# A change to a kernel

A Trainium2 kernel in raw Bass. Each change is traced through the code before it is run; then its result is given, and at the end why.

## The inputs

From the reference program:

~~~python
D_MODEL = 2048
BATCH = 1
SEQ = 256
DEPTH = 1
N_MEM = 256
EPS = 1e-6
CONV_WIDTH = D_MODEL
CONV_K = 31
GLA_HEADS = 4
GLA_DK = D_MODEL // 2
GLA_DV = D_MODEL
GLA_DKH = GLA_DK // GLA_HEADS
GLA_DVH = GLA_DV // GLA_HEADS
GLA_RANK = 16
GLA_TAU = 16.0
CHUNK = 64
MEM_HEADS = 4
MEM_HD = 128
MEM_WIDTH = MEM_HEADS * MEM_HD
N_BRANCH = 3
SPLIT_SIZES = [
    CONV_WIDTH,
    CONV_WIDTH,
    CONV_WIDTH,
    GLA_DK,
    GLA_DK,
    GLA_DV,
    GLA_DV,
    GLA_RANK,
    MEM_WIDTH,
    MEM_WIDTH,
    N_BRANCH * D_MODEL,
]
SPLITS = [int(s) for s in np.cumsum(SPLIT_SIZES)[:-1]]
D_IN = int(sum(SPLIT_SIZES))
_first_inputs = first_inputs
_narrow_inputs = first_inputs
N_HEADS = 16
HEAD_DIM = 128
N_KV_HEADS = 4
KV_REP = N_HEADS // N_KV_HEADS
D_ATTN = N_HEADS * HEAD_DIM
D_KV = N_KV_HEADS * HEAD_DIM
IDX_HEADS = 8
IDX_DIM = 64
TOPK_MAX = 256
Q_BLOCK = 128
SGU_CHUNK = 128
SGU_GROUPS = 16
D_SGU = D_MODEL
SGU_GROUP_DIM = D_SGU // SGU_GROUPS
D_FF = 4 * D_MODEL
def setup_inputs(seed=0):
    out = dict(first_inputs(seed))
    for name, value in second_inputs(seed + 1).items():
        if name != "x":
            out[name + "_2"] = value
    for name, value in third_inputs(seed + 2).items():
        if name != "x":
            out[name + "_3"] = value
    return out
def setup_inputs(seed=0):
    import zlib
    import numpy as np
    out = dict(_drawn_inputs(seed))
    spreads = {}
    factors = {}
    for name, (base, spread) in spreads.items():
        noise = np.random.default_rng([zlib.crc32(name.encode()), seed]).standard_normal(out[name].shape)
        drawn = base * np.exp(spread * noise) if base else spread * noise
        out[name] = __import__('jax').numpy.asarray(drawn.astype(out[name].dtype))
    for name, factor in factors.items():
        out[name] = (out[name] * factor).astype(out[name].dtype)
    return out
~~~

## The kernel

This version passes the check below. Parts that the changes do not touch are left out, as marked.

~~~python
from contextlib import ExitStack
import numpy as np
import concourse.bass as bass
from concourse import mybir
F32 = mybir.dt.float32
F32R = mybir.dt.float32r
ACT = mybir.ActivationFunctionType
ALU = mybir.AluOpType
AX = mybir.AxisListType
P = 128
T = 256
TT = T // P
D = 2048
DC = D // P
EPS = 1e-6
GLA_HEADS, GLA_LEVELS = 4, 7
# ... lines 17 to 22 left out
    def add(name, units, kc=DC, cols=256):
# ... lines 24 to 33 left out
        for part, c in FF_ORDER:
# ... lines 35 to 50 left out
    _n += _c
NVEC = _n
class Stage:
# ... lines 54 to 59 stand in the diff
    split_by = {}
    gains = []
def by_quarter(end, groups):
    return [end - groups + -(-(q + 1) * groups // 4) for q in range(4)]
def build(nc, ins, out, blocks):
    plan = stream_plan(blocks)
    units = [(name, u, kc, cols) for name, n, kc, cols in plan for u in range(n)]
    with ExitStack() as ctx:
        def sb(name, shape):
            return ctx.enter_context(nc.sbuf_tensor(name, shape, F32))
        def sem(name):
            return ctx.enter_context(nc.semaphore(name))
        def twin(name, shape):
            at = -(-nc.sbuf_base // 32) * 32
            return sb(name, shape), nc.alloc_sbuf_tensor_at(name + "_r", shape, F32R, offset=at)
# ... lines 75 to 81 stand in the diff
        vecs = sb("vecs", [P, NVEC])
        ones = sb("ones", [P, P])
        ident = sb("ident", [P, P])
        stat = sb("stat", [P, 4, T])
        small = sb("small", [P, 64])
        psg = ctx.enter_context(nc.psum_tensor("ps_gemm", [P, 4, 512], F32))
        psa = ctx.enter_context(nc.psum_tensor("ps_aux", [P, 4, 512], F32))
# ... lines 89 to 95 stand in the diff
        hi_used = sem("w_hi_used")
        quarters_done = sem("quarters_done")
        split_in = sem("split_in")
        split_hi = sem("split_hi")
        split_done = sem("split_done")
# ... lines 101 to 106 stand in the diff
        gains_in = sem("gains_in")
        st = Stage()
        st.gains, st.split_by = [], {}
        flow = []
        tables_at = -(-nc.sbuf_base // 32) * 32
        class Tables:
            def __init__(s):
                s.at = tables_at
            def sb(s, name, shape):
                at, s.at = s.at, s.at + -(-4 * int(np.prod(shape[1:])) // 32) * 32
                return nc.alloc_sbuf_tensor_at(name, shape, F32, offset=at)
        class stage:
            def __init__(s):
                s.programs = {}
# ... lines 121 to 163 left out
        def prefetch(sp, g0, n):
            g, end = g0 + 2, min(g0 + n + 2, len(units))
            while g < end:
# ... lines 167 to 170 left out
                if pairs >= 2:
                    u0 = units[g][1]
                    with sp.Fori(0, pairs, 1) as i:
                        for j in range(2):
                            for h in range(2):
                                sp.wait_ge(quarters_done, 8 * i + (4 * (g + j) + 2 * h - 6))
# ... lines 177 to 179 left out
                for _ in range(run):
                    for h in range(2):
                        sp.wait_ge(quarters_done, 4 * g + 2 * h - 6)
# ... lines 183 to 187 left out
        def round_weights(act, i2, g, q):
            slot, part, size, n = quarter_of(g, q)
            act.wait_ge(w_ready[slot], 8 * i2 + 16 * (g // 2 + 1))
            if n >= 2:
                act.wait_ge(hi_used, 4 * i2 + (n - 1))
                act.wait_ge(lo_ready, 4 * i2 + (n - 1))
            nc.scalar.activation(w_hi[q % 2][:, 0:size], ring[slot][:, part], ACT.Copy).then_inc(hi_ready, 1)
        def rest_of_weights(dve, i2, g, q):
# ... lines 196 to 228 stand in the diff
                    pe.wait_ge(bank_free, i2 + (g0 + j + 1))
                for q in quarters:
                    ring_slot, part, _, n = quarter_of(g0 + j, q)
                    whi, wlo = w_hi[q % 2], ring_lo[ring_slot][:, part]
                    def sweep(passes, first, last):
                        for c in range(TT if natural else cols // cw):
                            bank = psg[:, 2 * slot + c, :]
                            for k in range(kc // 4):
                                kk = q * (kc // 4) + k
                                for m, (w, r) in enumerate(passes):
                                    start = first and q == 0 and k == 0 and m == 0
                                    stop = last and q == 3 and k == kc // 4 - 1
                                    if natural:
                                        mm = nc.tensor.matmul(bank[:, 0:cols], r[:, kk, c * P:(c + 1) * P],
                                                              w[:, k * cols:(k + 1) * cols], start=start, stop=stop)
                                    else:
# ... lines 245 to 263 stand in the diff
                st.unit += s.n
                s.rhs, s.kind, s.dst, s.src, s.bias, s.scale, s.natural, s.at = rhs, kind, dst, src, bias, scale, natural, at
                s.after, s.rows, s.step = after, rows, step
                s.before = before
# ... lines 268 to 273 stand in the diff
                s.split0 = st.splits
                s.fresh = by_quarter(*st.split_by[after if type(after) is str else "last"]) if after else None
                if feeds and len(feeds[2]) == 2:
                    st.gains.append(feeds[2])
                if split or feeds:
                    st.splits += s.n
                    st.split_by[name] = st.split_by["last"] = (st.splits, s.n)
                s.sums, s.sq0, s.added0 = sums, norm_base[0], st.added
                if sums is not None:
                    st.added += s.n + 1
                    norm_base[0] += s.n
                    norm_base[1] += 1
                if kind not in ACT_ONLY + DVE_ONLY:
                    st.gated += s.n
                if kind in ("silu_mul", "gate_add", "mul_add", "relu2"):
                    st.mids += s.n
# ... lines 290 to 303 stand in the diff
                    assert looped % 2 == 0
                    with pe.Fori(peeled // 2, s.n // 2, 1) as i:
# ... lines 306 to 315 left out
            def feed_gain(s, c):
                return small[:, bass.ds(c, 1)] if len(s.feeds[2]) == 2 else vec(s.feeds[2][0], c)
            def chunks(s, buf, i2, j):
# ... lines 319 to 325 stand in the diff
                if s.natural:
                    d = s.dst[:, :, bass.ds(i2 * 256 + (j * 256 + s.at), 256)]
                elif s.kind not in ("copy_small", "copy_twice"):
                    d = s.chunks(s.dst, i2, j)
                else:
# ... lines 331 to 349 stand in the diff
            def dve_unit(s, dve, u):
# ... lines 351 to 359 stand in the diff
                    nc.scalar.activation(s.chunks(s.split[0], i2, j), s.chunks(s.dst, i2, j), ACT.Copy).then_inc(split_hi, 1)
                if s.feeds:
                    act.wait_ge(bank_free, i2 + (s.g0 + j + 3))
                    for c in range(2):
                        x, hi = (b[:, bass.ds(2 * i2 + (2 * j + c), 1), :].rearrange("p a t -> p (a t)") for b in (s.dst, s.feeds[0]))
                        a = nc.scalar.activation(hi, x, ACT.Identity, scale=s.feed_gain(2 * i2 + (2 * j + c)))
                    a.then_inc(split_hi, 1)
                if s.sums is not None:
                    act.wait_ge(bank_free, i2 + (s.g0 + j + 3))
                    nc.scalar.activation(s.chunks(s.sums, i2, j), s.chunks(s.dst, i2, j), ACT.Square).then_inc(sq_ready, 1)
            def dve_split(s, dve, i2, j):
                if s.split:
                    dve.wait_ge(split_hi, i2 + (s.split0 + j + 1))
                    hi, lo = (s.chunks(x, i2, j) for x in s.split)
                    nc.vector.tensor_tensor(lo, s.chunks(s.dst, i2, j), hi.bitcast(F32), ALU.subtract).then_inc(split_done, 1)
                if s.feeds:
                    dve.wait_ge(split_hi, i2 + (s.split0 + j + 1))
                    for c in range(2):
                        x, hi, lo = (b[:, bass.ds(2 * i2 + (2 * j + c), 1), :].rearrange("p a t -> p (a t)") for b in (s.dst, *s.feeds[0:2]))
                        a = nc.vector.scalar_tensor_tensor(out=lo, in0=x, scalar=s.feed_gain(2 * i2 + (2 * j + c)), in1=hi.bitcast(F32), op0=ALU.mult, op1=ALU.subtract)
                    a.then_inc(split_done, 1)
                if s.sums is not None:
                    total = stat[:, 0:2, :]
                    dve.wait_ge(sq_ready, i2 + (s.sq0 + j + 1))
                    dve.wait_ge(squares_added, i2 + (s.added0 + j + 1))
                    if s.gain:
                        for c in range(2):
                            k = 2 * i2 + (2 * j + c)
                            nc.vector.scalar_tensor_tensor(out=stat[:, 2 + c, :], in0=s.sums[:, bass.ds(k, 1), :].rearrange("p a t -> p (a t)"),
# ... lines 389 to 398 stand in the diff
                    nc.scalar.activation(d, ps, ACT.Copy, scale=s.scale).then_inc(bank_free, 1)
                    return
                if s.kind == "copy_small":
                    nc.scalar.activation(s.dst, psg[0:s.dst.shape[0], 2 * slot, 0:T], ACT.Copy).then_inc(bank_free, 1)
                    return
                if s.kind == "copy_twice":
# ... lines 405 to 407 left out
                    a.then_inc(bank_free, 1)
                    return
                if s.kind in ("sig", "bias"):
                    for c in range(2):
                        o = s.dst[:, bass.ds(2 * i2 + (2 * j + c + s.at), 1), :].rearrange("p a t -> p (a t)")
                        a = nc.scalar.activation(o, ps[:, c, :], ACT.Sigmoid if s.kind == "sig" else ACT.Identity,
                                                 bias=vec(s.bias[0], 2 * i2 + (2 * j + c + s.bias[1])) if s.bias else 0.0)
                    a.then_inc(bank_free, 1)
# ... lines 416 to 418 left out
                act.wait_ge(bank_free, i2 + (s.g0 + j + 1))
                if s.kind in ("gate_set", "gate_add") and s.bias:
                    for c in range(2):
                        a = nc.scalar.activation(tmp[slot][:, c, :], ps[:, c, :], ACT.Sigmoid,
                                                 bias=vec(s.bias[0], 2 * i2 + (2 * j + c + s.bias[1])))
# ... lines 424 to 427 left out
            def dve(s, dve):
                if s.feeds and len(s.feeds[2]) == 2:
                    g, h = (vecs[:, VEC_AT[x]:VEC_AT[x] + DC] for x in s.feeds[2])
                    nc.vector.tensor_tensor(small[:, 0:DC], g, h, ALU.mult).then_inc(gains_in, 1)
                    dve.wait_ge(gains_in, st.gains.index(s.feeds[2]) + 1)
                if s.sums is not None:
                    if s.gain:
                        g = vecs[:, VEC_AT[s.gain]:VEC_AT[s.gain] + DC]
                        nc.vector.tensor_tensor(small[:, 40:40 + DC], g, g, ALU.mult)
                        nc.vector.memset(stat[:, 2:4, :], 0.0)
# ... lines 438 to 459 stand in the diff
                                                           in1=o, op0=ALU.add, op1=ALU.mult)
# ... lines 461 to 467 stand in the diff
                    return
                if s.written:
# ... lines 470 to 472 left out
                if s.kind == "sig_mul":
                    last = nc.vector.tensor_tensor(d, t, d, ALU.mult)
                elif s.kind == "silu":
                    last = nc.vector.tensor_tensor(d, ps, t, ALU.mult)
                elif s.kind == "relu2":
                    nc.vector.tensor_tensor(tmp2[slot][:, :, :], t, t, ALU.mult).then_inc(dve_mid, 1)
                    dve.wait_ge(dve_mid, i2 + (s.mid0 + j + 1))
                    last = nc.vector.tensor_tensor(d, tmp2[slot][:, :, :], by_token(2), ALU.mult)
                elif s.kind == "gate_set":
                    last = nc.vector.tensor_tensor(d, t, s.src[:, bass.ds(2 * i2 + 2 * j, 2), :], ALU.mult)
                else:
# ... lines 484 to 489 left out
                    last = nc.vector.tensor_tensor(d, tmp2[slot][:, :, :], d,
# ... lines 491 to 493 left out
            def __init__(s, *args, dve_body=None, loads=(), pre=None, dve_pre=None, loads_after=None, sp_first=None, ahead=None):
                s.sp_first, s.ahead = sp_first, ahead
                s.prods = [Prod(*a[0], **a[1]) for a in args]
                s.dve_body, s.loads, s.pre, s.dve_pre = dve_body, loads, pre, dve_pre
                s.loads_after = loads_after
                if loads:
                    (s.loaded,) = stage_sems("loaded")
# ... lines 501 to 543 left out
        def products(*args, **kw):
            run = Run(*args, **kw)
            with stage() as block:
                @block.sync
                def _(sp):
                    run.sp(sp)
                @block.tensor
                def _(pe):
                    run.pe(pe)
                @block.scalar
                def _(act):
                    run.act(act)
                @block.vector
                def _(dve):
                    run.dve(dve)
            return run
        class Split:
            def __init__(s, groups, make, raw, hi, lo):
                s.groups, s.make, s.raw, s.hi, s.lo = groups, make, raw, hi, lo
                s.made0, s.split0 = st.made, st.splits
                st.made += groups
                st.splits += groups
                st.split_by["last"] = (st.splits, groups)
# ... lines 567 to 577 left out
        def G(*a, **k):
            return (a, k)
# ... lines 580 to 599 left out
        def rms(dve, link, sums, roots, n, ps=None, out=None):
# ... lines 601 to 609 left out
        def make_split(src, dst, n, gain, split, pick=lambda c: stat[:, 3, :]):
# ... lines 611 to 736 left out
        def first_product(lead, then, gain, src, split, sums, factors, opening=None, mid=None, loads=(), dve_body=None):
# ... lines 738 to 750 left out
                (spilled,) = stage_sems("spilled")
# ... lines 752 to 847 left out
            def __init__(s, x, squares, split, gain):
                s.x, s.squares, s.split, s.gain = x, squares, split, gain
                s.x_in = stage_sems(*[f"x_in{q}" for q in range(4)])
                s.vecs_in, s.consts = stage_sems("vecs_in", "consts_in")
                st.splits += 4
                st.split_by["last"] = (st.splits, 4)
                norm_base[0] += 4
# ... lines 855 to 891 left out
        def last_norm(src, gain, dst, add=None, add_in=None):
# ... lines 893 to 1070 left out
        S = arena
        H = pair(1, 0)
        state = {"x": ins["x_t"]}
        def enter(gain, then, **kw):
            split = (arena_r[1], arena_r[0])
            (name, _, _), lead = then[0][0], dict(then[0][1])
            if st.unit == 0:
                opening = Opening(S[0], S[7], (arena_r[4], arena_r[8]), gain)
                first = G(name, pair(4, 8), "scaled", after=True, **lead)
                return first_product(first, then[1:], gain, S[0], split, None, lambda c: vcol(gain, c), opening=opening, **kw)
            src, gain1, feeds, sums = state["left"]
            spill = nc.dram_tensor(f"residual_{gain}", (P, DC, T), F32, kind="Internal").ap()
            state["x"] = spill
            first = G(name, pair(*feeds), "scaled", after=True, **lead)
            return first_product(first, then[1:], gain, src, split, sums, lambda c: small[:, c:c + 1], mid=(spill, S[8], gain1), **kw)
        def block_1(own):
# ... lines 1087 to 1090 left out
            U, CV = S[3], S[5]
# ... lines 1092 to 1106 left out
            def first_taps(dve, prods):
                (conv_b,) = prods
                dve.wait_ge(bank_free, conv_b.g0 + 2)
                for u in range(2):
                    conv_b.dve_unit(dve, u)
                dve.wait_ge(bank_free, conv_b.g0 + 2 + 2)
# ... lines 1113 to 1118 left out
            def other_taps(dve, prods):
                g0, rounds = prods[0].g0, DC // 4 - 1
                dve.wait_ge(bank_free, g0 + 2)
                n = 4 * sum(p.n for p in prods) // rounds
                with dve.Fori(0, rounds, 1) as r:
# ... lines 1124 to 1130 stand in the diff
                              G("gla_v", H, "copy", dst=Vn, natural=True), G("gate0", H, "sig", dst=Y, bias=("b_gate", 0)), dve_body=other_taps,
                              loads=(("level_masks", masks[:, :, :]), ("w_alpha2", wal2)))
            quarter = lambda buf: (lambda q: buf[:, 4 * q:4 * q + 4, :])
            gated = Split(4, lambda dve, q: nc.vector.tensor_tensor(quarter(CV)(q), quarter(CV)(q), quarter(U)(q), ALU.mult),
# ... lines 1135 to 1150 stand in the diff
                return mm
# ... lines 1152 to 1162 stand in the diff
            B, LA = S[4], S[3]
            def z_pe(pe):
                pe.wait_ge(tables.loaded, 32)
                pe.wait_ge(bank_free, alpha.g0 + 3)
                for c in range(8):
                    mm = nc.tensor.matmul(psa[:, c // 2, (c % 2) * T:(c % 2 + 1) * T], wal2[:, c * P:(c + 1) * P],
                                          alpha_t, start=True, stop=True)
                mm.then_inc(z_done, 1)
            def z_act(act, n):
# ... lines 1172 to 1174 left out
                if n == 13:
                    act.wait_ge(z_log, 1)
                    nc.scalar.activation(LA[:, 8:16, :], LA[:, 0:8, :], ACT.Ln, bias=1.0).then_inc(z_log, 1)
# ... lines 1178 to 1198 left out
                    v.tensor_tensor_scan(B[:, c, :], LA[:, c, :], LA[:, c, :], 0.0, ALU.add, ALU.bypass).then_inc(decays_in, 1)
            return z_pe, z_act, z_dve
        def gla_output(O, CV, M, o_used, top_done):
# ... lines 1202 to 1208 stand in the diff
            n = 4
            mean = psa[:, 0:2, :].rearrange("p b (k t) -> p (b k) t", k=2)
            with stage() as block:
# ... lines 1212 to 1331 left out
        def gated_linear_attention(QK, Vn, masks, stt, tables, decays_in):
# ... lines 1333 to 1342 left out
            with stage() as block:
# ... lines 1344 to 1454 left out
                def _(pe):
# ... lines 1456 to 1459 left out
                    for h in range(GLA_HEADS):
# ... lines 1461 to 1485 left out
                        for c in range(4):
                            if c > 1:
                                pe.wait_ge(o_used, 4 * h + c - 1)
                            col, bank = (4 * h + c) * P, psa[:, 1 + 2 * (c % 2), :]
                            nc.tensor.matmul(bank[:, 0:T], Vn[:, 0, col:col + P], stt[:, 0, :], start=True, stop=False)
                            nc.tensor.matmul(bank[:, P:T], Vn[:, 1, col:col + P], stt[:, 1, P:T], start=False, stop=True).then_inc(o_done, 1)
# ... lines 1492 to 1500 left out
        def rwkv(own):
            sb = own.sb
            RK, VD, LW, AA = S[2], S[3], S[4], S[5]
            spill_g = nc.dram_tensor("gate_rwkv_spill", (P, DC, T), F32, kind="Internal").ap()
            blk = sb("head_ones", [P, P])
            masks64 = sb("chunk_masks", [P, 2, 2, CH])
# ... lines 1507 to 1513 stand in the diff
            TS, KK, W2 = S[8], VD[:, 8:16, :], S[7][0:96, :, :].rearrange("p c t -> p (c t)")
            side = Prod("gate_rwkv", H, "sig", dst=S[6])
            steps, tanh_in, tanh_out, low_done, low_used, kk_in, kk_squared, kk_sums, kk_root = stage_sems(
# ... lines 1517 to 1519 left out
            with stage() as block:
                @block.sync
                def _(sp):
                    side.sp(sp)
                    for q in range(4):
                        sp.wait_ge(bank_free, side.g0 + 2 * q + 4)
# ... lines 1526 to 2201 left out
        def mla(own):
            QA, QN, RO = S[2], S[5], S[6]
# ... lines 2204 to 2209 left out
            def rotated(dve, prods):
# ... lines 2211 to 2230 left out
                dve.wait_ge(bank_free, q_nope.g0 + 2)
# ... lines 2232 to 2240 left out
            def qk(h, ps):
                half = slice(64 * (h % 2), 64 * (h % 2) + 64)
                for t in range(TT):
                    tk = slice(t * P, (t + 1) * P)
                    terms = [(QN[:, h, tk], QN[:, 8 + h, :]), (RO[half, h // 2, tk], QA[half, 8, :])]
                    for n, (left, right) in enumerate(terms if t == 0 else terms[::-1]):
                        mm = nc.tensor.matmul(ps[:, t * T:(t + 1) * T], left, right, start=n == 0, stop=n == 1)
                return mm
# ... lines 2249 to 2258 stand in the diff
        def block_2(own):
            tri = own.sb("causal_t", [P, P])
            w_out = sparse_attention(own, tri)
            X = S[6]
            steps = []
# ... lines 2264 to 2273 stand in the diff
        def feed_forward(w_out, steps):
            _, b_sums, _, _, _, _ = norm_base
# ... lines 2276 to 2323 left out
        def sparse_attention(own, tri):
            sb = own.sb
            Q, KI, V4 = S[2], S[3], S[3]
            wi = sb("index_weights", [P, TT, IH])
            onehot = flat(S[7][0:RB], 8, 10)
            rel = sb("rel_bias_sb", [RB, NH])
            exch = sb("exchange", [P, P])
# ... lines 2331 to 2338 stand in the diff
            RBs = [S[5], S[6]]
            RBv = [r[:, 0:12, :].rearrange("p c t -> p (c t)").rearrange("p (h z) -> p h z", h=8) for r in RBs]
            scratch = nc.dram_tensor("bias_scratch", (NH, 512), F32, kind="Internal").ap()
            pe_b, act_b, dma_b = stage_sems("bias_done", "bias_copied", "bias_moved")
            idx_done, relu_done, steps, scaled = stage_sems("index_done", "relu_done", "dve_steps", "scaled")
            keys_in, weights_turned = stage_sems("index_keys_in", "index_weights_turned")
            RL = S[7][:, 0:2, :]
            SC = S[7][:, 2:4, :]
            WK = S[7][:, 4:6, :]
# ... lines 2348 to 2457 left out
            U, VS = S[4], S[7]
# ... lines 2459 to 2468 left out
            def chunks(n):
                x, p = gelus[n]
                return x[:, 2 * p:2 * p + 2, :]
# ... lines 2472 to 2528 left out
            def loads(sp, qk_done):
# ... lines 2530 to 2535 left out
                act_first=act_first, dve_between=dve_between, loads=loads, table=(dma_b, 48))
            gate_a.written = oc_done
# ... lines 2538 to 2544 stand in the diff
                def _(sp):
                    sp.wait_ge(qk_done, NH)
                    sp.wait_ge(spilled, 64)
                    sp.dma_start(X[:, :, :], residual).then_inc(x_in, 16)
# ... lines 2549 to 2551 left out
                def _(pe):
                    def mixes(a):
                        if a == 0:
                            pe.wait_ge(mix_in, 3)
                        for g in range(a, min(a + 2, 16)):
                            ps = psa[:, g % 4, :]
# ... lines 2558 to 2561 left out
                            nc.tensor.matmul(ps[:, T:T + P], ones[:, :], ws[:, g, :], start=True, stop=True).then_inc(mix, 1)
# ... lines 2563 to 2623 left out
        for n, part in ((1, block_1), (2, block_2), (3, block_3)):
# ... lines 2625 to 2629 left out
def to_units(w, cols=256):
# ... lines 2631 to 2642 left out
    at = 0
# ... lines 2644 to 2656 left out
    cols = []
# ... lines 2658 to 2668 left out
    for name, lo, hi in (("sa_q", 0, 2048), ("sa_k", 2048, 2560), ("sa_v", 2560, 3072), ("sa_qi", 3072, 3584),
                         ("sgu_u", 3656, 5704), ("sgu_v", 5704, 7752), ("gate_a", 7752, 9800), ("gate_b", 9800, 11848)):
# ... lines 2671 to 2681 left out
    for name, lo, hi in (("rwkv_rk", 1088, 3136), ("rwkv_v", 3136, 4160), ("z_mla", 4544, 5568), ("z_rwkv", 5568, 6592),
                         ("gate_mla", 6592, 8640), ("gate_rwkv", 8640, 10688), ("mla_qkv_a", 0, 1024)):
# ... lines 2684 to 2720 left out
    for d, (after, before) in enumerate(((row < col, row > col), (row > col, row < col))):
# ... lines 2722 to 2733 left out
def kernel(**inputs):
# ... lines 2735 to 2738 left out
    ins = {k: nc.dram_tensor("in_" + k, v.shape, F32, kind="ExternalInput").ap() for k, v in arrays.items()}
# ... lines 2740 to 2744 left out
~~~

## The check

Each version is built for the chip and then run in the instruction-level simulator with its race detector on. The run must end, and the outputs must be finite and agree with the reference within bounds. A version can fail by a data race, a semaphore race, a deadlock, NaN or inf, wrong values, a read of memory that it has not written, or a refusal by the build. The simulator fills memory that was never written with NaN and refuses most reads of bytes that still belong to an earlier tile.

## Change 1, to the kernel above

~~~diff
--- before.py
+++ after.py
@@ -54,6 +54,8 @@
     unit = 0
     gated = 0
     mids = 0
+    halves = 0
+    totals = 0
     made = 0
     added = 0
     splits = 0
@@ -75,7 +77,10 @@
         HALF = DC * 256 // 2
         ring, ring_lo = zip(*[twin(f"ring{i}", [P, HALF]) for i in range(4)])
         w_hi = [ctx.enter_context(nc.sbuf_tensor(f"w_hi{i}", [P, HALF // 2], F32R)) for i in range(2)]
-        arena, arena_r = zip(*[twin(f"arena{i}", [P, DC, T]) for i in range(9)])
+        arenas_at = -(-nc.sbuf_base // 32) * 32
+        arena = [sb(f"arena{i}", [P, DC, T]) for i in range(9)]
+        arenas_r = nc.alloc_sbuf_tensor_at("arena_r", [P, 9, DC, T], F32R, offset=arenas_at)
+        arena_r = [arenas_r[:, i, :, :] for i in range(9)]
         Y, Tm = arena[2:4]
         tmp = [sb(f"act_tmp{i}", [P, 2, T]) for i in range(2)]
         tmp2 = [sb(f"dve_tmp{i}", [P, 2, T]) for i in range(2)]
@@ -89,7 +94,7 @@
         def vec(name, c):
             return vecs[:, bass.ds(c + VEC_AT[name], 1)]
         def pair(hi, lo, a=0, b=DC):
-            return arena_r[hi][:, a:b, :], arena_r[lo][:, a:b, :]
+            return arena_r[hi][:, a:b, :], arena_r[lo][:, a:b, :], arenas_r[:, min(hi, lo):max(hi, lo) + 1:abs(hi - lo), a:b, :], int(hi < lo)
         w_ready = [sem(f"w_ready{i}") for i in range(4)]
         hi_ready = sem("w_hi_ready")
         lo_ready = sem("w_lo_ready")
@@ -101,6 +106,8 @@
         bank_free = sem("bank_free")
         act_ready = sem("act_ready")
         dve_mid = sem("dve_mid")
+        half_copied = sem("half_copied")
+        totalled = sem("totalled")
         const_in = sem("const_in")
         out_done = sem("out_done")
         squares_added = sem("squares_added")
@@ -196,33 +203,36 @@
             slot, part, size, n = quarter_of(g, q)
             dve.wait_ge(hi_ready, 4 * i2 + (n + 1))
             nc.vector.tensor_tensor(ring_lo[slot][:, part], ring[slot][:, part], w_hi[q % 2][:, 0:size].bitcast(F32), ALU.subtract).then_inc(lo_ready, 1)
-        def unit_work(eng, quarter, g0, i2, j, epilogue, split):
+        def unit_work(eng, quarter, g0, i2, j, epilogue, split, late):
             more = g0 + j + 1 + (i2 if type(i2) is int else 0) < len(units)
             at, g = (0, g0 + j + i2) if type(i2) is int else (i2, g0 + j)
             quarter(eng, at, g, 2)
             quarter(eng, at, g, 3)
             if more:
                 quarter(eng, at, g + 1, 0)
-            epilogue(i2, j)
+            if not late:
+                epilogue(i2, j)
             if more:
                 quarter(eng, at, g + 1, 1)
+            if late:
+                epilogue(i2, j)
             split(i2, j)
-        def all_units(eng, quarter, g0, n, epilogue, split):
+        def all_units(eng, quarter, g0, n, epilogue, split, late=False):
             other = g0 + n >= len(units) or units[g0 + n][2:] != units[g0][2:]
             looped = n - 2 if other else n
             if looped >= 4:
                 assert n % 2 == 0
                 with eng.Fori(0, looped // 2, 1) as i:
                     for j in range(2):
-                        unit_work(eng, quarter, g0, 2 * i, j, epilogue, split)
+                        unit_work(eng, quarter, g0, 2 * i, j, epilogue, split, late)
             else:
                 looped = 0
             for u in range(looped, n):
-                unit_work(eng, quarter, g0, u - u % 2, u % 2, epilogue, split)
-        def pe_body(pe, g0, rhs, natural, fresh=None):
+                unit_work(eng, quarter, g0, u - u % 2, u % 2, epilogue, split, late)
+        def pe_body(pe, g0, rhs, natural, fresh=None, wide=False):
             name, _, kc, cols = units[g0]
             cw = 96 if cols == 192 else min(cols, P)
-            r_hi, r_lo = rhs
+            r_hi, r_lo, r_both, rest_half = rhs
             def body(i2, j, quarters=range(4)):
                 slot = (g0 + j) % 2
                 if 0 in quarters:
@@ -245,19 +255,30 @@
                                         mm = nc.tensor.matmul(bank[0:cw, 0:T], w[:, k * cols + c * cw:k * cols + (c + 1) * cw],
                                                               r[:, kk, :], start=start, stop=stop)
                         return mm
+                    def wide_sweep(first):
+                        for c in range(2):
+                            bank = psg[:, 2 * slot + c, :]
+                            halves = bank.rearrange("p (h t) -> p h t", h=2)
+                            for k in range(kc // 4):
+                                kk, w = q * (kc // 4) + k, (whi if first else wlo)[:, k * cols + c * P:k * cols + (c + 1) * P]
+                                if first:
+                                    mm = nc.tensor.matmul(halves, w, r_both[:, :, kk, :], start=q == 0 and k == 0, stop=False)
+                                else:
+                                    mm = nc.tensor.matmul(halves[:, rest_half, :], w, r_hi[:, kk, :], start=False, stop=q == 3 and k == kc // 4 - 1)
+                        return mm
                     if fresh is not None:
                         pe.wait_ge(split_done, fresh[q])
                     pe.wait_ge(hi_ready, 4 * i2 + (n + 1))
-                    sweep([(whi, r_hi), (whi, r_lo)], True, False).then_inc(hi_used, 1)
+                    (wide_sweep(True) if wide else sweep([(whi, r_hi), (whi, r_lo)], True, False)).then_inc(hi_used, 1)
                     pe.wait_ge(lo_ready, 4 * i2 + (n + 1))
-                    sweep([(wlo, r_hi)], False, True).then_inc(quarters_done, 1)
+                    (wide_sweep(False) if wide else sweep([(wlo, r_hi)], False, True)).then_inc(quarters_done, 1)
             return body
         ACT_ONLY = ("copy", "bias", "copy_small", "copy_twice", "copy_groups", "sig")
         DVE_ONLY = ("resid", "bias_mul", "mul_add", "scaled")
         def by_token(n):
             return stat[:, 3:4, :].broadcast_to([P, n, T])
         class Prod:
-            def __init__(s, name, rhs, kind, dst=None, src=None, bias=None, scale=1.0, natural=False, at=0, after=False, rows=P, step=2, split=None, needs_loads=False, sums=None, also=None, before=None, gain=None, feeds=None):
+            def __init__(s, name, rhs, kind, dst=None, src=None, bias=None, scale=1.0, natural=False, at=0, after=False, rows=P, step=2, split=None, needs_loads=False, sums=None, also=None, before=None, gain=None, feeds=None, wide=False):
                 s.g0 = st.unit
                 assert units[s.g0][:2] == (name, 0), (units[s.g0], name)
                 s.n = [x[1] for x in plan if x[0] == name][0]
@@ -268,6 +289,12 @@
                 s.also = also
                 s.feeds = feeds
                 s.written = None
+                assert not (wide and (natural or rows != P))
+                s.wide, s.total0, s.half0 = wide, st.totals, st.halves
+                if wide:
+                    st.halves += s.n
+                if wide and kind != "copy":
+                    st.totals += s.n
                 s.gain = gain
                 s.split, s.needs_loads = split, needs_loads
                 s.act0, s.mid0 = st.gated, st.mids
@@ -290,14 +317,14 @@
             def sp(s, sp):
                 prefetch(sp, s.g0, s.n)
             def pe(s, pe):
-                body = pe_body(pe, s.g0, s.rhs, s.natural)
+                body = pe_body(pe, s.g0, s.rhs, s.natural, wide=s.wide)
                 peeled = 2 if s.fresh is not None else 0
                 looped = s.n - peeled if s.n >= 4 + peeled else 0
                 if looped == 0:
                     peeled = s.n
                 for u in range(peeled):
                     if u == 0 and s.fresh is not None:
-                        pe_body(pe, s.g0, s.rhs, s.natural, s.fresh)(0, 0)
+                        pe_body(pe, s.g0, s.rhs, s.natural, s.fresh, s.wide)(0, 0)
                     else:
                         body(u - u % 2, u % 2)
                 if looped:
@@ -319,7 +346,7 @@
                 return buf[0:s.rows, bass.ds(s.step * i2 + (s.step * j + s.at), 2), :]
             def views(s, i2, j):
                 slot = (s.g0 + j) % 2
-                ps = psg[0:s.rows, 2 * slot:2 * slot + 2, 0:T]
+                ps = tmp2[slot][:, :, :] if s.wide else psg[0:s.rows, 2 * slot:2 * slot + 2, 0:T]
                 if s.kind == "copy_groups":
                     by_group = "p t (g n) -> p t g n"
                     return slot, ps.rearrange(by_group, g=2), s.dst[:, 2 * (i2 + j):2 * (i2 + j) + 2, :].rearrange("p g (t n) -> p t g n", t=TT)
@@ -331,19 +358,40 @@
                     d = None
                 return slot, ps, d
             def act(s, act):
-                all_units(act, round_weights, s.g0, s.n, lambda i2, j: s.act_epilogue(act, i2, j), lambda i2, j: s.act_split(act, i2, j))
+                all_units(act, round_weights, s.g0, s.n, lambda i2, j: s.act_epilogue(act, i2, j), lambda i2, j: s.act_split(act, i2, j), s.wide)
             def act_part(s, act, u, part):
                 s.part(round_weights, s.act_epilogue, act, u, part)
             def dve_part(s, dve, u, part):
                 s.part(rest_of_weights, s.dve_epilogue, dve, u, part)
             def part(s, quarter, epilogue, eng, u, part):
                 g = s.g0 + u
-                if part == 3:
+                if part == 3 and not s.wide:
                     epilogue(eng, u - u % 2, u % 2)
                 if part < 2:
                     quarter(eng, 0, g, part + 2)
                 elif g + 1 < len(units):
                     quarter(eng, 0, g + 1, part - 2)
+                if part == 3 and s.wide:
+                    epilogue(eng, u - u % 2, u % 2)
+            def halves(s, j):
+                slot = (s.g0 + j) % 2
+                both = psg[:, 2 * slot:2 * slot + 2, :].rearrange("p c (h t) -> p c h t", h=2)
+                return slot, both[:, :, 0, :], both[:, :, 1, :]
+            def half_out(s, act, i2, j):
+                slot, _, second = s.halves(j)
+                act.wait_ge(quarters_done, 4 * i2 + (4 * (s.g0 + j) + 4))
+                act.wait_ge(bank_free, i2 + (s.g0 + j + 1))
+                nc.scalar.activation(tmp[slot][:, :, :], second, ACT.Copy, scale=s.scale if s.kind == "copy" else 1.0).then_inc(half_copied, 1)
+            def total(s, dve, i2, j):
+                slot, first, _ = s.halves(j)
+                dve.wait_ge(bank_free, i2 + (s.g0 + j + 2))
+                dve.wait_ge(half_copied, i2 + (s.half0 + j + 1))
+                if s.kind == "copy" and s.scale != 1.0:
+                    nc.vector.scalar_tensor_tensor(out=s.chunks(s.dst, i2, j), in0=first, scalar=s.scale, in1=tmp[slot][:, :, :], op0=ALU.mult, op1=ALU.add).then_inc(bank_free, 1)
+                elif s.kind == "copy":
+                    nc.vector.tensor_tensor(s.chunks(s.dst, i2, j), first, tmp[slot][:, :, :], ALU.add).then_inc(bank_free, 1)
+                else:
+                    nc.vector.tensor_tensor(tmp2[slot][:, :, :], first, tmp[slot][:, :, :], ALU.add).then_inc(totalled, 1)
             def act_unit(s, act, u):
                 for part in range(4):
                     s.act_part(act, u, part)
@@ -351,9 +399,9 @@
                 for part in range(4):
                     s.dve_part(dve, u, part)
             def pe_unit(s, pe, u):
-                pe_body(pe, s.g0, s.rhs, s.natural, s.fresh if u == 0 else None)(u - u % 2, u % 2)
+                pe_body(pe, s.g0, s.rhs, s.natural, s.fresh if u == 0 else None, s.wide)(u - u % 2, u % 2)
             def pe_quarter(s, pe, u, q):
-                pe_body(pe, s.g0, s.rhs, s.natural, s.fresh if u == 0 else None)(u - u % 2, u % 2, (q,))
+                pe_body(pe, s.g0, s.rhs, s.natural, s.fresh if u == 0 else None, s.wide)(u - u % 2, u % 2, (q,))
             def act_split(s, act, i2, j):
                 if s.split:
                     act.wait_ge(bank_free, i2 + (s.g0 + j + 3))
@@ -389,10 +437,16 @@
                                                            scalar=small[:, bass.ds(k + 40, 1)], in1=stat[:, 2 + c, :], op0=ALU.mult, op1=ALU.add)
                     nc.vector.tensor_tensor(total, total, s.chunks(s.sums, i2, j), ALU.add).then_inc(squares_added, 1)
             def act_epilogue(s, act, i2, j):
-                if s.kind in DVE_ONLY:
+                if s.kind in DVE_ONLY and not s.wide:
                     return
                 slot, ps, d = s.views(i2, j)
-                act.wait_ge(quarters_done, 4 * i2 + (4 * (s.g0 + j) + 4))
+                if s.wide:
+                    s.half_out(act, i2, j)
+                    if s.kind == "copy" or s.kind in DVE_ONLY:
+                        return
+                    act.wait_ge(totalled, i2 + (s.total0 + j + 1))
+                else:
+                    act.wait_ge(quarters_done, 4 * i2 + (4 * (s.g0 + j) + 4))
                 if s.kind in ACT_ONLY:
                     act.wait_ge(bank_free, i2 + (s.g0 + j + 2))
                 if s.kind in ("copy", "copy_groups"):
@@ -438,22 +492,31 @@
                     nc.vector.memset(stat[:, 0:2, :], 0.0).then_inc(squares_added, 1)
                 if s.kind not in ACT_ONLY:
                     dve.wait_ge(bank_free, s.g0 + 2)
-                all_units(dve, rest_of_weights, s.g0, s.n, lambda i2, j: s.dve_epilogue(dve, i2, j), lambda i2, j: s.dve_split(dve, i2, j))
+                all_units(dve, rest_of_weights, s.g0, s.n, lambda i2, j: s.dve_epilogue(dve, i2, j), lambda i2, j: s.dve_split(dve, i2, j), s.wide)
             def dve_epilogue(s, dve, i2, j):
-                if s.kind in ACT_ONLY:
-                    return
+                if s.wide:
+                    s.total(dve, i2, j)
+                if s.kind not in ACT_ONLY:
+                    s.dve_finish(dve, i2, j)
+            def dve_finish(s, dve, i2, j):
                 slot, ps, d = s.views(i2, j)
-                dve.wait_ge(bank_free, i2 + (s.g0 + j + 2))
+                if s.wide:
+                    dve.wait_ge(totalled, i2 + (s.total0 + j + 1))
+                else:
+                    dve.wait_ge(bank_free, i2 + (s.g0 + j + 2))
                 if s.kind == "scaled":
-                    dve.wait_ge(quarters_done, 4 * i2 + (4 * (s.g0 + j) + 4))
+                    if not s.wide:
+                        dve.wait_ge(quarters_done, 4 * i2 + (4 * (s.g0 + j) + 4))
                     nc.vector.scalar_tensor_tensor(out=d, in0=ps, scalar=s.scale, in1=by_token(2), op0=ALU.mult, op1=ALU.mult).then_inc(bank_free, 1)
                     return
                 if s.kind == "resid":
-                    dve.wait_ge(quarters_done, 4 * i2 + (4 * (s.g0 + j) + 4))
+                    if not s.wide:
+                        dve.wait_ge(quarters_done, 4 * i2 + (4 * (s.g0 + j) + 4))
                     nc.vector.tensor_tensor(d, ps, d, ALU.add).then_inc(bank_free, 1)
                     return
                 if s.kind == "bias_mul":
-                    dve.wait_ge(quarters_done, 4 * i2 + (4 * (s.g0 + j) + 4))
+                    if not s.wide:
+                        dve.wait_ge(quarters_done, 4 * i2 + (4 * (s.g0 + j) + 4))
                     for c in range(2):
                         o = s.dst[:, bass.ds(2 * i2 + (2 * j + c), 1), :].rearrange("p a t -> p (a t)")
                         a = nc.vector.scalar_tensor_tensor(out=o, in0=ps[:, c, :], scalar=vec(s.bias, 2 * i2 + (2 * j + c)) if s.bias else 0.0,
@@ -461,7 +524,8 @@
                     a.then_inc(bank_free, 1)
                     return
                 if s.kind == "mul_add":
-                    dve.wait_ge(quarters_done, 4 * i2 + (4 * (s.g0 + j) + 4))
+                    if not s.wide:
+                        dve.wait_ge(quarters_done, 4 * i2 + (4 * (s.g0 + j) + 4))
                     nc.vector.tensor_tensor(tmp2[slot][:, :, :], ps, s.src[:, bass.ds(2 * i2 + 2 * j, 2), :], ALU.mult).then_inc(dve_mid, 1)
                     dve.wait_ge(dve_mid, i2 + (s.mid0 + j + 1))
                     nc.vector.tensor_tensor(d, tmp2[slot][:, :, :], d, ALU.add).then_inc(bank_free, 1)
@@ -1124,7 +1188,7 @@
                     for i in range(n):
                         rest_of_weights(dve, (n // 4) * r, g0 + (i + 2) // 4, (i + 2) % 4)
                         taps(dve, r + 1, i * 4 * K31 // n, (i + 1) * 4 * K31 // n)
-            enter("ln_in_g", (G("conv_a", H, "copy", dst=U), G("conv_b", H, "sig_mul", dst=U)), dve_body=first_taps)
+            enter("ln_in_g", (G("conv_a", H, "copy", dst=U, wide=True), G("conv_b", H, "sig_mul", dst=U)), dve_body=first_taps)
             QK, V = S[6], S[7]
             Vn = V[:, :, :].rearrange("p c t -> p (c t)").rearrange("p (t n) -> p t n", t=TT)
             tables = products(G("gla_q", H, "copy", dst=QK, scale=1.0 / 16, step=4), G("gla_k", H, "copy", dst=QK, at=2, step=4),
@@ -1135,16 +1199,16 @@
                           quarter(CV), quarter(arena_r[8]), quarter(arena_r[5]))
             summed = stage_sems("z_done", "z_abs", "z_log", "decays_in")
             layer_norm_silu(CV, "conv_ln_g", "conv_ln_b", S[8], G("conv_z", H, "silu", dst=U), U, gated, lambda q: (conv_step, 4 * K31 * (q + 1)),
-                            (G("alpha", H, "copy_small", dst=alpha_t), G("conv_out", pair(8, 5), "bias_mul", after=True, dst=Y, bias="b_conv_out")),
+                            (G("alpha", H, "copy_small", dst=alpha_t), G("conv_out", pair(8, 5), "bias_mul", after=True, dst=Y, bias="b_conv_out", wide=True)),
                             lambda alpha: log_decays(alpha, alpha_t, wal2, tables, *summed))
             o_used, top_done = gated_linear_attention(QK, Vn, masks, stt, tables, summed[3])
             O = QK
             M, MH, MQ, MV = S[4], pair(7, 4), S[6], S[5]
             gla_output(O, CV, M, o_used, top_done)
             MVn = MV[:, 0:4, :].rearrange("p c t -> p (c t)").rearrange("p (t n) -> p t n", t=TT)
-            products(G("gate2a", H, "sig", dst=Tm, bias=("b_gate", 32)),
-                     G("mem_k", MH, "copy", after=True, dst=MQ), G("mem_v", MH, "copy", dst=MVn, natural=True),
-                     G("mem_q", H, "copy", dst=MQ, at=4, scale=float(128 ** -0.5)))
+            products(G("gate2a", H, "sig", dst=Tm, bias=("b_gate", 32), wide=True),
+                     G("mem_k", MH, "copy", after=True, dst=MQ, wide=True), G("mem_v", MH, "copy", dst=MVn, natural=True),
+                     G("mem_q", H, "copy", dst=MQ, at=4, scale=float(128 ** -0.5), wide=True))
             def mem_qk(h, ps):
                 for t in range(TT):
                     mm = nc.tensor.matmul(ps[:, t * T:(t + 1) * T], MQ[:, 4 + h, t * P:(t + 1) * P], MQ[:, h, :], start=True, stop=True)
@@ -1152,11 +1216,11 @@
             PB = S[8][:, 0:4, :].rearrange("p (b t) s -> p b t s", b=2)
             PT = S[8][:, 4:8, :].rearrange("p (b t) s -> p b t s", b=2)
             _, _, o_done, oc_done = attention(MEM_HEADS, mem_qk, lambda h, s: MVn[:, s, h * P:(h + 1) * P], lambda h: MQ[:, 8 + h, :], PB, PT,
-                                        side=(G("gate2b", H, "sig", dst=Tm, at=8, bias=("b_gate", 40)),))
+                                        side=(G("gate2b", H, "sig", dst=Tm, at=8, bias=("b_gate", 40), wide=True),))
             X = S[5]
             ending = products(G("mem_z", H, "silu_mul", dst=MQ, at=8, split=(arena_r[8], arena_r[6])),
                      G("mem_out", pair(8, 6, 8, 12), "mul_add", after=True, dst=Y, src=Tm, split=(arena_r[4], arena_r[2])),
-                     G("w_out", pair(4, 2), "resid", after=True, dst=X, needs_loads=True, sums=S[7], gain="final_g", feeds=(arena_r[6], arena_r[3], ("final_g", "norm1_g_2"))), loads=((state["x"], X[:, :, :]),),
+                     G("w_out", pair(4, 2), "resid", after=True, dst=X, needs_loads=True, sums=S[7], gain="final_g", feeds=(arena_r[6], arena_r[3], ("final_g", "norm1_g_2")), wide=True), loads=((state["x"], X[:, :, :]),),
                      loads_after=(o_done, MEM_HEADS), dve_pre=lambda dve: dve.wait_ge(oc_done, MEM_HEADS))
             state["left"] = (X, "final_g", (6, 3), ending.prods[-1])
         def log_decays(alpha, alpha_t, wal2, tables, z_done, z_abs, z_log, decays_in):
@@ -1202,7 +1266,7 @@
             b_sq, b_sums, b_in, b_root, _, _ = norm_base
             gla_z = Prod("gla_z", H, "silu_mul", dst=CV, split=(arena_r[8], arena_r[5]), also=Tm)
             state["gla_z"] = gla_z
-            gla_out = Prod("gla_out", pair(8, 5), "mul_add", after=True, dst=Y, src=Tm)
+            gla_out = Prod("gla_out", pair(8, 5), "mul_add", after=True, dst=Y, src=Tm, wide=True)
             mem = make_split(M, M, DC, "mem_ln_g", (arena_r[7], arena_r[4]))
             mem_in, folds = stage_sems("mem_in", "squares_folded")
             squares, mem_squares = S[8], S[6]
@@ -1507,7 +1571,7 @@
             m16_ts = sb("mask16_ts", [P, 2, CH])
             m16_st = sb("mask16_st", [P, 2, CH])
             reset = sb("chunk_reset", [P, T])
-            tables, spilled = enter("g_pre_3", (G("rwkv_rk", H, "copy", dst=RK), G("rwkv_v", H, "copy", dst=VD),
+            tables, spilled = enter("g_pre_3", (G("rwkv_rk", H, "copy", dst=RK, wide=True), G("rwkv_v", H, "copy", dst=VD, wide=True),
                      G("rwkv_da", H, "copy", dst=AA, at=12, rows=96)),
                      loads=(("head_ones", blk[:, :]), ("rwkv_w2", S[7][0:96, :, :]), ("chunk_masks", masks64[:, :, :, :]),
                             ("mask16_ts", m16_ts[:, :, :]), ("mask16_st", m16_st[:, :, :]), ("chunk_reset", reset[:, :])))
@@ -2249,10 +2313,10 @@
             PB = S[4][:, 0:4, :].rearrange("p (b t) s -> p b t s", b=2)
             PT = S[4][:, 4:8, :].rearrange("p (b t) s -> p b t s", b=2)
             (gate_mla,), _, o_done, _ = attention(8, qk, lambda h, s: VN[:, s, h * P:(h + 1) * P], lambda h: OA[:, h, :], PB, PT,
-                      side=(G("gate_mla", H, "sig", dst=S[7]),), quarters=28, split=(arena_r[2], arena_r[3]),
+                      side=(G("gate_mla", H, "sig", dst=S[7], wide=True),), quarters=28, split=(arena_r[2], arena_r[3]),
                       gate=([S[k][:, 8:12, :] for k in (4, 3)], [S[k][:, 12:16, :] for k in (4, 3)], lambda h: S[4 - h % 2][:, 8 + h // 2, :]))
             ending = products(G("br_mla", pair(2, 3), "mul_add", after=True, dst=S[8], src=S[7], split=(arena_r[5], arena_r[8])),
-                              G("w_out_3", pair(5, 8), "copy", after=True, dst=Tm, sums=S[4]), loads=((state["x"], S[6][:, :, :]),),
+                              G("w_out_3", pair(5, 8), "copy", after=True, dst=Tm, sums=S[4], wide=True), loads=((state["x"], S[6][:, :, :]),),
                               loads_after=(o_done, 8), ahead=(gate_mla, 7))
             return ending.loaded
         IH, NH, NKV, TOPK, RB = 8, 16, 4, 64, 32
@@ -2264,10 +2328,10 @@
             for part, c in FF_ORDER:
                 F, hi = 2 + c % 2, 7 + c % 2
                 if part == 1:
-                    steps.append(G(f"ff1_{c}", pair(1, 5), "relu2", dst=S[F], split=(arena_r[hi], arena_r[F])))
+                    steps.append(G(f"ff1_{c}", pair(1, 5), "relu2", dst=S[F], split=(arena_r[hi], arena_r[F]), wide=True))
                 else:
                     steps.append(G(f"ff2_{c}", pair(hi, F), "resid", after=f"ff1_{c}", dst=X, sums=S[4] if c == 3 else None, gain="final_g_2" if c == 3 else None,
-                                   feeds=(arena_r[7], arena_r[5], ("final_g_2", "g_pre_3")) if c == 3 else None))
+                                   feeds=(arena_r[7], arena_r[5], ("final_g_2", "g_pre_3")) if c == 3 else None, wide=True))
             steps[0] = (steps[0][0], {**steps[0][1], "after": True})
             last = feed_forward(w_out, steps)
             state["left"] = (X, "final_g_2", (7, 5), last)
@@ -2331,8 +2395,8 @@
             bvec = flat(S[7][0:NH], 10, 12)
             causal = sb("causal", [P, 2, TT, T])
             VN = V4[:, 12:16, :].rearrange("p c t -> p (c t)").rearrange("p (t n) -> p t n", t=TT)
-            tables, spilled = enter("norm1_g_2", (G("sa_q", H, "copy", dst=Q, scale=float(128 ** -0.5)), G("sa_k", H, "copy", dst=KI),
-                     G("sa_v", H, "copy", dst=VN, natural=True), G("sa_qi", H, "copy", dst=KI, at=4),
+            tables, spilled = enter("norm1_g_2", (G("sa_q", H, "copy", dst=Q, scale=float(128 ** -0.5), wide=True), G("sa_k", H, "copy", dst=KI, wide=True),
+                     G("sa_v", H, "copy", dst=VN, natural=True), G("sa_qi", H, "copy", dst=KI, at=4, wide=True),
                      G("sa_ki", H, "copy_small", dst=KI[0:72, 9, :])),
                      loads=(("bucket_onehot", onehot), ("rel_bias", rel[:, :]), ("exchange", exch[:, :]),
                             ("causal", causal[:, :, :, :]), ("causal_t", tri[:, :])))
@@ -2538,7 +2602,7 @@
             residual = state["x"]
             X = S[6]
             gate_b = Prod("gate_b", H, "gate_add", dst=Q, src=VS, split=(arena_r[3], arena_r[2]))
-            w_out = Prod("w_out_2", pair(3, 2), "resid", after=True, dst=X, sums=S[4], feeds=(arena_r[1], arena_r[5], ("norm2_g_2",)))
+            w_out = Prod("w_out_2", pair(3, 2), "resid", after=True, dst=X, sums=S[4], feeds=(arena_r[1], arena_r[5], ("norm2_g_2",)), wide=True)
             (x_in,) = stage_sems("x_in")
             with stage() as block:
                 @block.sync
~~~

### Trace

**Step 1. The diff in order.**
- Counters `halves` and `totals` are added to `Stage`.
- The nine twins become nine F32 arenas and one F32R tensor `arenas_r` [P,9,16,256]. `arena_r[i]` is now a slice of it.
- `pair` returns four values: hi, lo, a strided view of both, and an index.
- Two semaphores are added, `half_copied` (ACT) and `totalled` (DVE).
- `unit_work` gains `late`, which moves the epilogue behind quarter (g+1, 1).
- `pe_body` gains `wide_sweep`, with 512 moving columns over both halves of a `psg` bank.
- `Prod` gains `wide`, `half_out` (ACT: second half to `tmp`) and `total` (DVE: first half plus `tmp`, to `dst` or `tmp2`). `views` returns `tmp2` for wide products.
- The epilogues wait on `totalled` instead of `quarters_done`. `part` moves its epilogue too.
- `wide=True` goes on many products, among them conv_a, conv_out, gate2a/b, w_out, ff1/ff2, gate_mla and rwkv_rk.

**Step 2. Does `arenas_r` lie over the arenas?** One arena is 16·256·4 = 16384 bytes per partition, a multiple of 32, so nine consecutive ones need no padding. `arenas_at` is rounded to 32 exactly as `twin` rounded it. Arena i starts at `arenas_at + 16384·i`, as does `arenas_r[:, i]`. Total space does not grow.

**Step 3. The slice in `pair`.** `min:max+1:abs(hi-lo)` gives (4,8) → 4:9:4 → {4,8}; (1,0) → 0:2:1 → {0,1}; (7,2) → 2:8:5 → {2,7}. There are always two entries. The step is 4096·|hi−lo| elements. The Trainium skill's SBUF page says that a step of 32768 does not fit the 16-bit field, which would need a difference of 8. The largest printed difference is 5 (ff2: 7 with 2, 8 with 3), giving 20480. The partition step is one row, carried by dim 0. Legal.

**Step 4. What the PE sums.** For q=0, k=0, `start` covers all 512 columns of the bank, which is 2 KiB and exactly one bank. Each c has its own bank, so neither start clears the other's bits. Later `whi` matmuls add `whi·r_min` to half 0 and `whi·r_max` to half 1. The `wlo` matmuls add `wlo·r_hi` to `rest_half`. For (4,8), hi<lo, so `rest_half`=1, the lo half; for (1,0) it is 0, again the lo half. The two halves sum to whi·hi + whi·lo + wlo·hi, the same three terms as before. Half 0 or 1 never gets `stop`, though the last `wlo` matmul into its bank does; the PSUM page says the last flag has no observable effect on hardware. `assert not (wide and (natural or rows != P))` excludes `natural` layouts and those with `rows` other than P.

**Step 5. Bank counts.** PE waits for g+1 on `bank_free` before unit g, so the count is g+3 once unit g is freed.
- `half_out` waits for quarters_done 4g+4 and bank_free g+1. Unit g−2, the last tenant of `tmp[slot]`, is finished.
- `total` waits for bank_free g+2 (unit g−1 freed) and for half_copied half0+u+1. ACT read the same banks, and that read completes before the increment, so no two engines share the bank. PE completion comes through ACT's wait.

Units g and g+1 use banks 0–1 and 2–3 alternately, so ACT on g+1 never meets DVE on g.

**Step 6. Can bank_free increments pass each other?** A wide copy is now freed by DVE, after its g+2 wait. A following ACT-only unit waits for g+2 on ACT before it increments. A wide sig unit also waits for g+2. A wide relu2, resid or mul_add frees after `total`, which has that wait. The increments are chained in every mixture.

**Step 7. Numbering.** `half0` and `total0` are taken before the additions. `halves` grows for each wide product, `totals` only for non-copy ones, matching `total`'s `else` branch. First unit: waits for half0+1. In Fori with i=1, j=1: half0+2+1+1 = half0+4. Last of eight: half0+8. The lead product passed through `enter` takes `wide` along in `**lead` and becomes "scaled", so it counts in both.

**Step 8. Do in-place uses of `tmp2` and `tmp` collide?** relu2: `total` writes tmp2, ACT waits `totalled`, reads tmp2 and overwrites tmp, which DVE has finished reading. DVE's `t*t` into tmp2 must follow `act_ready`; that wait lies in left-out lines. mul_add multiplies tmp2 in place after `totalled` and then waits on `dve_mid`. sig: ACT reads tmp2 and frees the bank; the next tenant's `total` waits for g+4 when it is unit g+2. Closed on the printed lines apart from the left-out act_ready wait.

**Step 9. Scaling.** A copy scales the second half on ACT and the first half in `scalar_tensor_tensor`, each once. "scaled" (sa_q) uses 1.0 in `half_out` and `s.scale` only in `dve_finish`. No factor is applied twice. `total` takes one PSUM input and one SBUF input, within the rule of one tensor input from PSUM.

**Step 10. Does the later epilogue hang?** Take unit g=10 on ACT. Quarter (11,1) has n=45 and waits for hi_used 44 and lo_ready 44. PE reaches hi_used 44 in unit 10 itself, which needs only bank_free 11, meaning unit 8 freed. lo_ready 44 is DVE's quarter (10,3), also before its epilogue. DVE's (11,1) waits for hi_ready 46, which ACT issues before its own epilogue. Then ACT runs half_out, DVE total, and ACT continues on `totalled`. There is no cycle. At the next unit, (11,2) waits for hi_used 45, and PE (11,0) needs bank_free 12, unit 9 freed. With `fresh`, PE unit 11 waits for split_done; unit 10's splits need only unit 10's epilogue. No cycle appears there either. `part` keeps the same order on both engines.

**Step 11. New mutual waits in hand-ordered stages.** In attention (gate2b, gate_mla) ACT's sig now waits for DVE. In feed_forward, ACT's relu waits for `totalled`, so a DVE wait for an ACT root ahead of unit 0 would matter. In layer_norm_silu, DVE's bias_mul waits for ACT beside `z_act`. The orders of those bodies are left out, so no cycle can be shown or excluded. Whether those bodies borrow `tmp` or `tmp2` is also unseen.

**Step 12. Readers of moved results.** w_out_3's dst is written by DVE instead of ACT. `act_split` waits for bank_free g+3 before the Square, which covers the DVE write. first_taps waits for conv_b.g0+2, the free of conv_a's last unit. For w_out, `feeds` writes arenas 6 and 3 while PE reads {2,4}; the step of 2 skips 3, so no bytes are shared.

**Step 13. Weighing.** No printed line yields a fault. The riskiest new access is DVE's write of `tmp2[slot]` in `total`; `dve.wait_ge(bank_free, i2 + (s.g0 + j + 2))` closes it. The remaining risk is a cycle between ACT and DVE in an unseen stage. The forecast is a pass, with a hang as the leading alternative.

Verdict before the run: it passes the check (chance of passing: 79 in 100).

### Result

The version passed the check. It also gave the right result on a Trainium2 chip.

## Why change 1 passed

A near version read memory that it had not written, or went out of bounds:

~~~text
RuntimeError: Attempt to read data for sbuf tensor arenas_r_62 (id: 34) accessed memory that's potentially conflicting with
  - arena4_r_57 (line 76, 
~~~

From that version to this one:

~~~diff
--- before.py
+++ after.py
@@ -79,6 +79,7 @@
         w_hi = [ctx.enter_context(nc.sbuf_tensor(f"w_hi{i}", [P, HALF // 2], F32R)) for i in range(2)]
         arenas_at = -(-nc.sbuf_base // 32) * 32
-        arena, arena_r = zip(*[twin(f"arena{i}", [P, DC, T]) for i in range(9)])
-        arenas_r = nc.alloc_sbuf_tensor_at("arenas_r", [P, 9, DC, T], F32R, offset=arenas_at)
+        arena = [sb(f"arena{i}", [P, DC, T]) for i in range(9)]
+        arenas_r = nc.alloc_sbuf_tensor_at("arena_r", [P, 9, DC, T], F32R, offset=arenas_at)
+        arena_r = [arenas_r[:, i, :, :] for i in range(9)]
         Y, Tm = arena[2:4]
         tmp = [sb(f"act_tmp{i}", [P, 2, T]) for i in range(2)]
~~~

The place where this could most easily have broken is the name under which the split halves are written and read. `wide_sweep` reads `r_both[:, :, kk, :]`, a slice of `arenas_r`. The halves are written through `arena_r[i]`: `act_split` writes hi, `dve_split` writes lo and reads `hi.bitcast(F32)`.

In the near version `arena_r` came from `twin`, so each hi or lo was written to its own tensor, such as `arena4_r`. `arenas_r` was a further tensor over the same bytes, and nothing had been written under its name. The message says this: a read of `arenas_r_62` is "potentially conflicting with" `arena4_r_57`. The message as printed names no instruction; the reader is likely a matmul in `wide_sweep`, because the printed code reads `arenas_r` only there.

Here `arena_r = [arenas_r[:, i, :, :] for i in range(9)]` makes writer and reader slices of one tensor. The F32 `arena` still overlies it, but the printed split code writes the halves through `arena_r` and the matmuls read them through `arena_r` or `arenas_r`.

The rule, that in most reads bytes must be read under the tensor that last wrote them, is inferred from the message and from the repair that passed. The byte addresses agree in both versions, so the refusal is about bookkeeping; the near version on a chip is not run.

The arithmetic also holds: one `start` covers the 2 KiB bank, `rest_half` picks the lo half, and `bank_free` g+2 orders `total`.

The trace in hindsight. Steps 4, 5 and 10 carried the forecast: the sums, the bank counts and the order around the later epilogue. Step 2 matched byte offsets only; it did not ask under which tensor name the halves are written before `r_both` reads them, which is what the near version broke, although step 1 recorded that `arena_r[i]` is a slice. The riskiest access named in step 13, `tmp2[slot]`, was another one. Step 8 left the `act_ready` wait open, step 10 took n=45 though the body of `quarter_of` is not printed, and step 11 left the hand-ordered stages open. The pass settles these doubts for the simulated build, and the chip gave the right result.

To carry over. When a change adds a wider view over buffers that already have an alias, check that every write read through the new view goes through that same tensor, not only that the byte offsets agree.
